# A change to a kernel

A Trainium2 kernel in Tile. Each change is traced through the code before it is run; then its result is given, and at the end why.

## The inputs

From the reference program:

~~~python
D_MODEL = 2048
BATCH = 1
SEQ = 1024
DEPTH = 1
GMLP_CHUNK = 128
GMLP_GROUPS = 4
GMLP_GROUP_DIM = 128
GMLP_WIDTH = GMLP_GROUPS * GMLP_GROUP_DIM
DN_HEADS = 8
DN_HEAD_DIM = 128
DN_WIDTH = DN_HEADS * DN_HEAD_DIM
DN_CONV = 4
DN_CHUNK = 64
XA_HEADS = 4
XA_HEAD_DIM = 128
XA_WIDTH = XA_HEADS * XA_HEAD_DIM
N_MEM = 256
MIX_WIDTH = GMLP_WIDTH + DN_WIDTH + XA_WIDTH
EPS = 1e-6
SEG_WIDTHS = (GMLP_WIDTH, GMLP_WIDTH, GMLP_WIDTH,
              DN_WIDTH, DN_WIDTH, DN_WIDTH, DN_WIDTH, DN_HEADS, DN_HEADS,
              XA_WIDTH, XA_WIDTH)
IN_WIDTH = sum(SEG_WIDTHS)
SPLIT_POINTS = tuple(sum(SEG_WIDTHS[:i + 1]) for i in range(len(SEG_WIDTHS) - 1))
kernel_name = "hybrid_gmlp_gated_deltanet_memxattn_block"
_drawn_inputs = setup_inputs
def setup_inputs(seed: int = 0) -> dict:
    key = jax.random.key(seed)
    ks = jax.random.split(key, 16)
    f32 = jnp.float32
    nrm = lambda k_, shp: jax.random.normal(k_, shp, f32)
    x = nrm(ks[0], (BATCH, SEQ, D_MODEL))
    mem = nrm(ks[1], (BATCH, N_MEM, D_MODEL))
    ln_g = 1.0 + 0.1 * nrm(ks[2], (DEPTH, D_MODEL))
    w_in = nrm(ks[3], (DEPTH, D_MODEL, IN_WIDTH)) * D_MODEL ** -0.5
    gmlp_ln_g = 1.0 + 0.1 * nrm(ks[4], (DEPTH, GMLP_WIDTH))
    gmlp_ln_b = 0.1 * nrm(ks[5], (DEPTH, GMLP_WIDTH))
    gmlp_ws = nrm(ks[6], (DEPTH, GMLP_GROUPS, GMLP_CHUNK, GMLP_CHUNK)) * GMLP_CHUNK ** -0.5
    gmlp_bs = 1.0 + 0.1 * nrm(ks[7], (DEPTH, GMLP_GROUPS, GMLP_CHUNK))
    conv_w = nrm(ks[8], (DEPTH, DN_CONV, 3 * DN_WIDTH)) * DN_CONV ** -0.5
    dn_a_log = jnp.log(jax.random.uniform(ks[9], (DEPTH, DN_HEADS), f32, minval=1.0, maxval=16.0))
    dt = jnp.exp(jax.random.uniform(ks[10], (DEPTH, DN_HEADS), f32,
                                    minval=math.log(1e-3), maxval=math.log(1e-1)))
    dn_dt_bias = dt + jnp.log(-jnp.expm1(-dt))
    dn_norm_g = 1.0 + 0.1 * nrm(ks[11], (DEPTH, DN_HEAD_DIM))
    mem_norm_g = 1.0 + 0.1 * nrm(ks[12], (DEPTH, D_MODEL))
    w_mem_kv = nrm(ks[13], (DEPTH, D_MODEL, 2 * XA_WIDTH)) * D_MODEL ** -0.5
    w_out = nrm(ks[14], (DEPTH, MIX_WIDTH, D_MODEL)) * MIX_WIDTH ** -0.5
    final_g = 1.0 + 0.1 * nrm(ks[15], (D_MODEL,))
    return {"x": x, "mem": mem, "ln_g": ln_g, "w_in": w_in,
            "gmlp_ln_g": gmlp_ln_g, "gmlp_ln_b": gmlp_ln_b, "gmlp_ws": gmlp_ws, "gmlp_bs": gmlp_bs,
            "conv_w": conv_w, "dn_a_log": dn_a_log, "dn_dt_bias": dn_dt_bias, "dn_norm_g": dn_norm_g,
            "mem_norm_g": mem_norm_g, "w_mem_kv": w_mem_kv, "w_out": w_out, "final_g": final_g}
def setup_inputs(seed=0):
    import zlib
    import numpy as np
    out = dict(_drawn_inputs(seed))
    spreads = {}
    factors = {'gmlp_ln_g': 4.471,
     'gmlp_ln_b': 4.129,
     'gmlp_bs': 3.209,
     'mem_norm_g': 8.0,
     'dn_norm_g': 3.029}
    for name, (base, spread) in spreads.items():
        noise = np.random.default_rng([zlib.crc32(name.encode()), seed]).standard_normal(out[name].shape)
        drawn = base * np.exp(spread * noise) if base else spread * noise
        out[name] = __import__('jax').numpy.asarray(drawn.astype(out[name].dtype))
    for name, factor in factors.items():
        out[name] = (out[name] * factor).astype(out[name].dtype)
    return out
~~~

## The kernel

This version passes the check below. Parts that the changes do not touch are left out, as marked.

~~~python
import heapq
import math
from contextlib import ExitStack, contextmanager
import concourse.bass as bass
import concourse.tile as tile
from concourse import mybir
from concourse._compat import with_exitstack
F32 = mybir.dt.float32
F32R = mybir.dt.float32r
AF = mybir.ActivationFunctionType
ALU = mybir.AluOpType
AX = mybir.AxisListType
PSUM = bass.MemoryType.PSUM
DRAM = bass.MemoryType.DRAM
P = 128
D = 2048
KT = D // P
NQ = 4
SEQ = 1024
HT = 512
NT = HT // P
NMEM = 256
GW, DW, XW = 512, 1024, 512
NG, NH, NX = 4, 8, 4
EPS = 1e-6
C_U, C_V, C_Z = 0, GW, 2 * GW
C_Q = 3 * GW
C_K = C_Q + DW
C_DV = C_K + DW
C_DZ = C_DV + DW
C_AB = C_DZ + DW
C_CQ = C_AB + 2 * NH
C_CZ = C_CQ + XW
KP = 4
NEG = -1.0e30
GELU_C = math.sqrt(2.0 / math.pi)
GELU_A = 0.044715
class Op:
    __slots__ = ("eng", "fn", "args", "kw", "cls", "idx", "cost", "lat", "nbytes", "lock", "n", "succ", "ready", "at")
class Engine:
    def __init__(self, plan, eng, ns):
        self.plan, self.eng, self.ns = plan, eng, ns
    def __getattr__(self, name):
        fn = getattr(self.ns, name)
        return lambda *a, **k: self.plan.add(self.eng, name, fn, a, k)
class Plan:
    SEEN = {"pe": 55.0, "act": 35.0, "dve": 35.0, "pool": 78.0, "sp": 60.0}
    SLACK = 600.0
    OVERLAP = {"pe": 0.0, "act": 90.0, "dve": 80.0, "pool": 50.0, "sp": 0.0}
    DMA_RATE = 300.0
    DMA_FIXED = 1300.0
    def __init__(self, nc):
        self.ops = []
        self.seen = {}
        self.heir = {}
        self.users = {}
        self.cls = 5.0
        self.gate = None
        self.pe = Engine(self, "pe", nc.tensor)
        self.act = Engine(self, "act", nc.scalar)
        self.dve = Engine(self, "dve", nc.vector)
        self.pool = Engine(self, "pool", nc.gpsimd)
        self.sp = Engine(self, "sp", nc.sync)
    @contextmanager
    def rank(self, cls):
        old, self.cls = self.cls, cls
        yield
        self.cls = old
    @contextmanager
    def behind(self, op):
        old, self.gate = self.gate, op
        yield
        self.gate = old
    def region(self, ap):
        name = ap.tensor.name
        step = list(ap.ap)
        if ap.space == PSUM:
            return name, 0, P, 1
        if ap.space == DRAM:
            return name, 0, 1, 1
        p0 = ap.offset // step[0][0]
        lo = ap.offset % step[0][0]
        at = {0}
        for s, n in step[1:-1]:
            at = {b + s * i for b in at for i in range(n)}
        s, n = step[-1]
        mask = 0
        for b in at:
            b0, b1 = (lo + b) >> 5, (lo + b + s * (n - 1)) >> 5
            mask |= ((1 << (b1 - b0 + 1)) - 1) << b0
        return name, p0, p0 + step[0][1], mask
    def add(self, eng, name, fn, args, kw):
        o = Op()
        o.eng, o.fn, o.args, o.kw, o.cls, o.idx = eng, fn, args, kw, self.cls, len(self.ops)
        o.succ, o.n, o.ready = [], 0, 0.0
        outs, ins = [], []
# ... lines 97 to 103 left out
        deps = set()
        if self.gate is not None:
            deps.add(self.gate)
        for write, aps in ((False, ins), (True, outs)):
            for ap in aps:
                key, p0, p1, mask = self.region(ap)
                log = self.seen.setdefault(key, [])
                keep = []
                for e in log:
                    q0, q1, m, w, op = e
                    if p0 < q1 and q0 < p1 and mask & m:
                        if (write or w) and op is not o:
                            deps.add(op)
                        if write and p0 <= q0 and q1 <= p1 and not m & ~mask:
                            continue
                    keep.append(e)
                keep.append((p0, p1, mask, write, o))
                self.seen[key] = keep
                if key in self.users:
                    self.users[key].append(o)
                    if write:
                        deps.update(self.users.get(self.heir[key], ()))
        for d in deps:
            d.succ.append(o)
        o.n = len(deps)
        self.ops.append(o)
        return o
    def price(self, o, name, outs, ins):
        out = outs[0]
        n = math.prod(out.shape[1:])
        both = [*outs, *ins]
        psum = any(i.space == PSUM for i in both)
        pointer = any(i.shape[-1] == 1 and math.prod(i.shape[1:]) == 1 for i in ins[1:])
        o.nbytes = o.lock = 0
        o.lat = 0.0
        if name == "dma_start":
            o.cost = 380.0 if o.eng == "sp" else 800.0
            rows = math.prod(out.shape[:-1])
            o.nbytes = max(4 * math.prod(out.shape), 512 * rows)
        elif o.eng == "pe":
            passes = 1 if ins[0].dtype == F32R else 2 if name == "transpose" else 4
            o.cost = max(13.3 + n / 2.4 * passes, 24.0 * out.shape[0] / 32 if out.shape[0] < P else 0.0)
            o.lat = 175.0
        elif o.eng == "act":
            o.cost = (165.0 if psum else 200.0) + 0.82 * n + (105.0 if pointer else 0.0)
            o.cost += 190.0 if "accum_out" in o.kw else 0.0
        elif o.eng == "dve":
            n = max([n] + [math.prod(i.shape[1:]) for i in ins])
            o.cost = (n + 151) / 0.96 + (60.0 if pointer and name == "scalar_tensor_tensor" else 0.0)
            o.lock = not psum and (name.startswith("tensor_") or name == "scalar_tensor_tensor")
            o.lock = o.lock and name != "tensor_reduce"
        else:
            o.lock = 1
            if name in ("memset", "affine_select"):
                o.cost = 100.0 + 0.83 * n * (1 if name == "memset" else 1.4)
            else:
                o.cost = 550.0 + 150.0 * (n - 1) if n < 8 else 200.0 + 2.1 * n
    def issue(self):
        free = dict.fromkeys(self.SEEN, 0.0)
        soon = {e: [] for e in free}
        now = {e: [] for e in free}
        held = {"dve": 0.0, "pool": 0.0}
        dma = 0.0
        for o in self.ops:
            if o.n == 0:
                heapq.heappush(soon[o.eng], (0.0, o.idx))
        left = len(self.ops)
        while left:
            best = None
            for e in free:
                if now[e]:
                    t = free[e]
                elif soon[e]:
                    t = max(free[e], soon[e][0][0])
                else:
                    continue
                if best is None or t < best[0]:
                    best = (t, e)
            t, e = best
            while soon[e] and soon[e][0][0] <= t:
                i = heapq.heappop(soon[e])[1]
                heapq.heappush(now[e], (self.ops[i].cls, i))
            o = self.ops[heapq.heappop(now[e])[1]]
            o.at = t
            left -= 1
            if o.lock:
                t = max(t, held["pool" if e == "dve" else "dve"])
            end = t + o.cost
            if o.lock:
                held[e] = end
            free[e] = end - min(self.OVERLAP[e], 0.5 * o.cost)
            done = end + o.lat
            if o.nbytes:
                dma = max(dma, end) + o.nbytes / self.DMA_RATE
                done = dma + self.DMA_FIXED
            for s in o.succ:
                if s.eng != e or o.nbytes:
                    when = done + self.SEEN[s.eng] + (self.SLACK if s.eng == "pe" else 0.0)
                elif e == "pe":
                    when = free[e]
                else:
                    when = end + 34.0
                s.ready = max(s.ready, when)
                s.n -= 1
                if s.n == 0:
                    heapq.heappush(soon[s.eng], (s.ready, s.idx))
        self.ops.sort(key=lambda o: (o.at, o.idx))
        for o in self.ops:
            o.fn(*o.args, **o.kw)
@with_exitstack
def kernel_body(
    ctx: ExitStack,
    tc: tile.TileContext,
    x: bass.AP,
    mem: bass.AP,
    ln_g: bass.AP,
    w_in: bass.AP,
    gmlp_ln_g: bass.AP,
    gmlp_ln_b: bass.AP,
    gmlp_ws: bass.AP,
    gmlp_bs: bass.AP,
    conv_w: bass.AP,
    dn_a_log: bass.AP,
    dn_dt_bias: bass.AP,
# ... lines 228 to 233 left out
):
    nc = tc.nc
    x, mem, w_in, out = x[0], mem[0], w_in[0], out[0]
    w_mem_kv, w_out, conv_w = w_mem_kv[0], w_out[0], conv_w[0]
    sb = ctx.enter_context(tc.tile_pool(name="sb", bufs=1))
    ps = ctx.enter_context(tc.tile_pool(name="ps", bufs=1, space=PSUM))
    dr = ctx.enter_context(tc.tile_pool(name="dr", bufs=1, space=DRAM))
    R = Plan(nc)
    V, S, G, PE, Q = R.dve, R.act, R.pool, R.pe, R.sp
    rank, behind = R.rank, R.behind
    def C(shape, name, dt=F32):
        return sb.tile(list(shape), dt, name=name, tag=name)[:]
    def DT(shape, name):
        return dr.tile(list(shape), F32, name=name, tag=name)[:]
    class Ring:
        def __init__(self, tag, n, shape, pool=sb, dt=F32):
            self.bufs = [pool.tile(list(shape), dt, name=f"{tag}{i}", tag=f"{tag}{i}")[:] for i in range(n)]
            self.i = 0
        def __call__(self):
            self.i += 1
            return self.bufs[(self.i - 1) % len(self.bufs)]
    class Slots:
        def __init__(self, tag, n, shape):
            self.tag, self.n, self.shape, self.names = tag, n, list(shape), []
        def __call__(self, dt=F32):
            i = len(self.names)
            t = sb.tile(self.shape, dt, name=f"{self.tag}_{i}", tag=self.tag, bufs=self.n)[:]
            self.names.append(t.tensor.name)
            R.users[t.tensor.name] = []
            R.heir[t.tensor.name] = self.names[i - self.n] if i >= self.n else None
            return t
    def bc(ap, n):
        return ap.unsqueeze(ap.ndim).to_broadcast(list(ap.shape) + [n])
    def rep(ap, n):
        return ap.unsqueeze(1).to_broadcast([ap.shape[0], n, ap.shape[1]])
    def tok(ap):
        return ap.rearrange("p (t c) -> p t c", c=P)
    ahq = [C([P, NT, 4, P], f"ahi{q}", F32R) for q in range(NQ)]
    alq = [C([P, NT, 4, P], f"alo{q}", F32R) for q in range(NQ)]
    ahi = [ahq[k // 4][:, :, k % 4] for k in range(KT)]
    alo = [alq[k // 4][:, :, k % 4] for k in range(KT)]
    wraw = Ring("wraw", 4, [P, HT])
    whi = Ring("whi", 5, [P, HT], dt=F32R)
    wlo = Ring("wlo", 5, [P, HT], dt=F32R)
    ring = {t: Slots(t, 4, [P, HT]) for t in ("kT", "qT", "vs", "kd", "ai")}
    ring |= {t: Slots(t, 2, [P, 2 * HT]) for t in ("inv", "gt")}
    ring["ut"] = Ring("ut", 2, [P, 2 * HT])
    ring["zg"] = Ring("zg", 4, [P, HT])
    ring["E"] = Ring("E", 2, [P, HT])
    ring["tn"] = Ring("tn", 4, [P, HT])
    ring["xr"] = Ring("xr", 2, [P, HT + 3])
    ring["hs"] = Ring("hs", 4, [P, 10, NT])
    jk = C([P, HT], "jk")
    small = Ring("small", 8, [P, 8])
    acc = [ps.tile([P, HT], F32, name=f"acc{i}", tag=f"acc{i}")[:] for i in range(4)]
    dnr = Ring("dn", 4, [P, HT], pool=ps)
    turn = {"acc": 0, "tp": 0}
    def main_bank():
        turn["acc"] += 1
        return acc[turn["acc"] % 2]
    def tpb():
        turn["tp"] += 1
        return acc[2 + turn["tp"] % 2]
    ident, ones, utri, mneg = (C([P, P], n) for n in ("ident", "ones", "utri", "mneg"))
    G.memset(ident, 0.0)
    G.affine_select(out=ident, in_=ident, compare_op=ALU.not_equal, fill=1.0, base=0,
                    pattern=[[-1, P]], channel_multiplier=1)
    G.memset(ones, 1.0)
    mhalf = C([P, 8], "mhalf")
    G.memset(mhalf, -0.5)
    def rsqrt_to(o, a):
        with rank(1):
            G.tensor_tensor(out=o, in0=a, in1=mhalf[:, : a.shape[1]], op=ALU.pow)
    def split_to(hi, lo, src, eng):
        S.copy(hi, src)
        eng.tensor_tensor(out=lo, in0=src, in1=hi, op=ALU.subtract)
    def raw_piece(src, cls=4):
        raw = wraw()
        v = raw if src.ndim == 2 else raw.rearrange("p (k c) -> p k c", k=src.shape[1])
        with rank(cls):
            Q.dma_start(v, src)
        return raw
    def split_piece(raw, eng):
        hi, lo = whi(), wlo()
        with rank(2):
            split_to(hi, lo, raw, eng)
        return hi, lo
    def w_piece(src, eng=None):
        return split_piece(raw_piece(src), eng or V)
    marks = []
    def mm(a, lhs, rhs, start, stop):
        with rank(9):
            return PE.matmul(a, lhs, rhs, start=start, stop=stop)
    def triple(a, l, r, start, stop):
        mm(a, l[0], r[0], start, False)
        mm(a, l[0], r[1], False, False)
        return mm(a, l[1], r[0], False, stop)
    def proj(w, c0, rhs, engs=None):
        n = math.prod(rhs(0)[0].shape[1:])
        a = main_bank()
        for kp in range(KT // KP):
            hi, lo = w_piece(
                w[kp * KP * P : (kp + 1) * KP * P, c0 : c0 + P].rearrange("(k p) c -> p k c", p=P),
                engs[kp % len(engs)] if engs else None,
            )
            hi, lo = tok(hi), tok(lo)
            for kk in range(KP):
                k = kp * KP + kk
                o = triple(a[:, :n], (hi[:, kk], lo[:, kk]), rhs(k), k == 0, k == KT - 1)
                if kk == 0:
                    marks.append(R.ops[-3])
        return a
    def ahl(k):
        return ahi[k], alo[k]
    def row_scale(xq):
        s = small()
        for c in range(4):
            S.activation(jk, xq[c], AF.Square, accum_out=s[:, c : c + 1])
        V.tensor_reduce(s[:, 4:5], s[:, 0:4], axis=AX.X, op=ALU.add)
        V.tensor_scalar(s[:, 4:5], s[:, 4:5], 1.0 / D, EPS, op0=ALU.mult, op1=ALU.add)
        rsqrt_to(s[:, 5:6], s[:, 4:5])
        return s[:, 5:6]
    def row_tiles(tag):
        return [b[:, i * HT : (i + 1) * HT] for b in (ring[tag](), ring[tag]()) for i in range(2)]
    mhl, mpair = [], []
    for i in range(KT // 2):
        h = ring[("kT", "qT")[i % 2]](F32R).rearrange("p (k n) -> p k n", k=2)
        l = ring[("vs", "kd")[i % 2]](F32R).rearrange("p (k n) -> p k n", k=2)
        mpair.append((h, l))
        mhl += [(h[:, j], l[:, j]) for j in range(2)]
    rows = C([P, P], "rows")
    mem_rows = [row_tiles("inv"), row_tiles("gt")]
    wv = []
    def load_mem(q):
        for mt in range(2):
            Q.dma_start(mem_rows[mt][q], mem[mt * P : (mt + 1) * P, q * HT : (q + 1) * HT])
    def load_wv(k):
        wv.append(raw_piece(w_mem_kv[k * P : (k + 1) * P, XW : 2 * XW], 5))
    load_mem(0)
    Q.dma_start(rows[0:96], conv_w.rearrange("k (c p) -> (k c) p", p=P))
    Q.dma_start(rows[96:112], ln_g[0].rearrange("(c p) -> c p", p=P))
    Q.dma_start(rows[112:128], mem_norm_g[0].rearrange("(c p) -> c p", p=P))
    load_wv(0)
    load_wv(1)
    load_mem(1)
    load_wv(2)
    load_wv(3)
    load_mem(2)
    load_mem(3)
    pt = dnr()
    PE.transpose(pt[:, 0:P], rows, ident)
    gcol = C([P, 32], "gcol")
    V.tensor_copy(gcol, pt[:, 96:128])
    cw = C([P, 96], "cw")
    V.tensor_scalar(cw, pt[:, 0:96], 0.5, None, op0=ALU.mult)
    def spread_mem(q, mt):
        tp = tpb()
        for k in range(4):
            PE.transpose(tp[:, k * P : (k + 1) * P], mem_rows[mt][q][:, k * P : (k + 1) * P], ident)
        hg = ring["tn"]()
        V.tensor_tensor(out=tok(hg), in0=tok(tp), in1=bc(gcol[:, 16 + 4 * q : 20 + 4 * q], P), op=ALU.mult)
        sl = slice(mt * P, (mt + 1) * P)
        for k in range(0, 4, 2):
            h, l = mpair[(4 * q + k) // 2]
            split_to(h[:, :, sl], l[:, :, sl], tok(hg)[:, k : k + 2], V)
    gb = [ring["zg"]() for _ in range(4)]
    x_rows = {}
    def load_x(tt, tag, after=(None,) * 4):
        x_rows[tt] = row_tiles(tag)
        for c in range(4):
            with behind(after[c] or R.gate):
                Q.dma_start(x_rows[tt][c], x[tt * P : (tt + 1) * P, c * HT : (c + 1) * HT])
    def prep(tt, put):
        xq = x_rows[tt]
        r = row_scale(xq)
        for q in range(NQ):
            V.scalar_tensor_tensor(xq[q], xq[q], r, gb[q], op0=ALU.mult, op1=ALU.mult)
            tp = tpb()
            for k in range(4):
                PE.transpose(tp[:, k * P : (k + 1) * P], xq[q][:, k * P : (k + 1) * P], ident)
            put(q, tok(tp))
    def put0(tt):
        def put(q, tp):
            split_to(ahq[q][:, tt], alq[q][:, tt], tp, V)
        return put
    vmark = []
    aa = [main_bank(), main_bank()]
    for k in range(KT):
        if k % 4 == 0:
            for mt in range(2):
                spread_mem(k // 4, mt)
        if k >= 4:
            load_wv(k)
        w = split_piece(wv[k], (G, V)[k % 2])
        for mt in range(2):
            sl = slice(mt * P, (mt + 1) * P)
            triple(aa[mt], (mhl[k][0][:, sl], mhl[k][1][:, sl]), w, k == 0, k == KT - 1)
        vmark.append(R.ops[-1])
    load_x(0, "ut", vmark[2:6])
    for c in range(4):
        with behind(vmark[6 + c]):
            Q.dma_start(gb[c], ln_g[0, c * HT : (c + 1) * HT].partition_broadcast(P))
    rm = []
    rm_d = DT([2, P, 1], "rmd")
    for mt in range(2):
        rm.append(C([P, 1], f"rm{mt}"))
        V.tensor_copy(rm[mt], row_scale(mem_rows[mt]))
        Q.dma_start(rm_d[mt], rm[mt])
    rmb = ring["E"]()[:, 0:NMEM]
    Q.dma_start(rmb, rm_d.rearrange("m p o -> (m p o)").partition_broadcast(P))
    kv_d = DT([2, NX, P, 2, NMEM], "kvd")
    for mt in range(2):
        t = [ring["ai"](F32R) for _ in range(2)]
        S.activation(t[0], aa[mt], AF.Copy, scale=rm[mt])
        V.scalar_tensor_tensor(t[1], aa[mt], rm[mt], t[0], op0=ALU.mult, op1=ALU.subtract)
        for i in range(2):
            Q.dma_start(
                kv_d[1, :, :, i, mt * P : (mt + 1) * P].rearrange("h p e -> p h e"),
                tok(t[i]).bitcast(F32),
            )
    load_x(1, "inv", vmark[11:15])
    prep(0, put0(0))
    for h in range(NX):
        a = proj(w_mem_kv, h * P, lambda k: mhl[k], (G, V))
        kf = ring["xr"]()[:, 0:NMEM]
        V.tensor_tensor(out=kf, in0=a[:, :NMEM], in1=rmb, op=ALU.mult)
        t = ring["ai"](F32R).rearrange("p (s m) -> p s m", s=2)
        split_to(t[:, 0], t[:, 1], kf, V)
        Q.dma_start(kv_d[0, h], t.bitcast(F32))
        if h < 2:
            load_x(2 + h, ("gt", "ut")[h], marks[-4:])
        if h > 0:
            prep(h, put0(h))
    R.gate = marks[5]
    G.affine_select(out=utri, in_=ones, compare_op=ALU.is_ge, fill=0.0, base=0,
                    pattern=[[1, P]], channel_multiplier=-1)
    G.memset(mneg, 0.0)
    G.affine_select(out=mneg, in_=mneg, compare_op=ALU.is_ge, fill=NEG, base=0,
                    pattern=[[1, P]], channel_multiplier=-1)
    rows2 = C([9, P], "rows2")
    Q.dma_start(rows2[0:4], gmlp_ln_g[0].rearrange("(c p) -> c p", p=P))
    Q.dma_start(rows2[4:8], gmlp_ln_b[0].rearrange("(c p) -> c p", p=P))
    Q.dma_start(rows2[8:9], dn_norm_g)
    dtb = C([P, NH], "dtb")
    Q.dma_start(dtb, dn_dt_bias[0].partition_broadcast(P))
    nal = C([P, NH], "nal")
    Q.dma_start(nal, dn_a_log[0].partition_broadcast(P))
    S.activation(nal, nal, AF.Exp)
    V.tensor_scalar(nal, nal, -1.0, None, op0=ALU.mult)
    pt = dnr()
    PE.transpose(pt[:, 0:9], rows2, ident[0:9, 0:9])
    col2 = C([P, 9], "col2")
    V.tensor_scalar(col2[:, 0:8], pt[:, 0:8], 0.25, None, op0=ALU.mult)
    V.tensor_scalar(col2[:, 8:9], pt[:, 8:9], 0.5, None, op0=ALU.mult)
    abf = ring["E"]()[:, 0 : KT * 16].rearrange("p (k c) -> p k c", c=16)
    Q.dma_start(abf, w_in[:, C_AB : C_AB + 16].rearrange("(k p) c -> p k c", p=P))
    abw = C([P, KT * 32 + 96], "abw", F32R)
    V.tensor_scalar(abw[:, KT * 32 :], ident[:, 0:96], 0.0, None, op0=ALU.mult)
    abv = abw[:, 0 : KT * 32].rearrange("p (k c) -> p k c", c=32)
    S.copy(abv[:, :, 0:16], abf)
    V.tensor_tensor(out=abv[:, :, 16:32], in0=abf, in1=abv[:, :, 0:16], op=ALU.subtract)
    halo = C([P, 24, 3], "halo")
    G.memset(halo, 0.0)
# ... lines 497 to 500 left out
    G.memset(tblk[0:64], 0.0)
    for u in ring["ut"].bufs:
        G.memset(u, 0.0)
    wsT = [C([P, P], f"wsT{g}") for g in range(NG)]
    bt = [C([P, P], f"bt{g}") for g in range(NG)]
    bsb = ring["E"]()
    Q.dma_start(bsb, gmlp_bs[0].rearrange("g t -> (g t)").partition_broadcast(P))
    V.tensor_scalar(bsb, bsb, 0.25, None, op0=ALU.mult)
    wt = tok(ring["E"]())
    Q.dma_start(wt, gmlp_ws[0].rearrange("g t s -> t g s"))
    tp = dnr()
    for g in range(NG):
        PE.transpose(tp[:, g * P : (g + 1) * P], wt[:, g], ident)
    for g in range(NG):
        V.tensor_tensor(out=wsT[g], in0=tp[:, g * P : (g + 1) * P], in1=utri, op=ALU.mult)
    tp = dnr()
    for g in range(NG):
        sl = slice(g * P, (g + 1) * P)
        PE.matmul(tp[:, sl], ones, wsT[g], start=True, stop=True)
        V.scalar_tensor_tensor(bt[g], tp[:, sl], col2[:, 4 + g : 5 + g], bsb[:, sl], op0=ALU.mult, op1=ALU.add)
    R.gate = None
    mix_d = [[DT([P, HT], f"mixd{h}_{k}") for k in range(KT)] for h in range(2)]
    hT_d = DT([KT, P, HT], "hTd")
    wide = [acc[2], acc[3], acc[0], acc[1]]
    def put1(tt):
        def put(q, tp):
            t = ring["tn"]()
            S.copy(t, tp.rearrange("p t c -> p (t c)"))
            Q.dma_start(hT_d[4 * q : 4 * q + 4, :, tt * P : (tt + 1) * P].rearrange("k p n -> p k n"), tok(t))
        return put
    def refill(src, k, eng, raw=None):
        if raw is None:
            raw = wraw()
        Q.dma_start(raw, src[k])
        split_to(ahi[k], alo[k], tok(raw), eng)
    def wide_banks():
        i = turn["acc"] % 2
        return [acc[2], acc[3], acc[1 - i], acc[i]]
    def half(hf):
        def project(c0):
            return proj(w_in, c0, ahl)
        def store_mix(k, t):
            Q.dma_start(mix_d[hf][k], t)
        def tanh_gate(a, o):
            t = ring["tn"]()
            with rank(1):
                S.activation(t, a, AF.Tanh, scale=0.5)
                V.scalar_tensor_tensor(o, t, 1.0, a, op0=ALU.add, op1=ALU.mult)
        def to_tokens(src):
            tp = tpb()
            for tt in range(NT):
                PE.transpose(tp[:, tt * P : (tt + 1) * P], src[:, tt * P : (tt + 1) * P], ident)
            return tok(tp)
        def gelu2(a, o):
            t = ring["tn"]()
            with rank(1):
                S.copy(o, a)
                S.activation(t, a, AF.Square)
            V.scalar_tensor_tensor(t, t, 1.0 / GELU_A, o, op0=ALU.add, op1=ALU.mult)
            S.activation(t, t, AF.Tanh, scale=GELU_A * GELU_C)
            V.scalar_tensor_tensor(o, t, 1.0, o, op0=ALU.add, op1=ALU.mult)
        vk = [ring[tag]() for tag in ("ai", "ai", "kd", "kd")]
        aa = wide_banks()
        for k in range(KT):
# ... lines 565 to 567 left out
            for tt in range(NT):
                sl = slice(tt * P, (tt + 1) * P)
                triple(aa[tt], (ahi[k][:, tt], alo[k][:, tt]), w, k == 0, k == KT - 1)
        for tt in (2, 3, 0, 1):
            gelu2(aa[tt], vk[tt])
        for tt in range(NT):
            s = small()
# ... lines 575 to 578 left out
            rsqrt_to(m[:, 2:3], m[:, 1:2])
            V.tensor_scalar(vk[tt], vk[tt], m[:, 0:1], m[:, 2:3], op0=ALU.subtract, op1=ALU.mult)
        for g in range(NG):
            u = ring["qT"]()
            gelu2(project(C_U + g * P), u)
            if hf == 0:
                with behind(marks[-4]):
                    load_x(NT + g, ("inv", "gt")[g % 2])
                    prep(NT + g, put1(g))
            z = ring["kT"]()
            tanh_gate(project(C_Z + g * P), z)
            V.tensor_tensor(out=z, in0=z, in1=u, op=ALU.mult)
            d = tpb()
            for tt in range(NT):
                PE.matmul(d[:, tt * P : (tt + 1) * P], vk[tt][:, g * P : (g + 1) * P], wsT[g],
                          start=True, stop=True)
            V.scalar_tensor_tensor(tok(u), tok(d), col2[:, g : g + 1], rep(bt[g], NT), op0=ALU.mult, op1=ALU.add)
            V.tensor_tensor(out=u, in0=u, in1=z, op=ALU.mult)
            store_mix(g, u)
        sm = 1.0 / math.sqrt(P)
        mkT, mv = [], []
        for i in range(NX // 2):
            for j, (tag, to) in enumerate((("gt", mkT), ("inv", mv))):
                t = ring[tag](F32R).rearrange("p (h s m) -> p h s m", h=2, s=2)
                G.dma_start(t, kv_d[j, 2 * i : 2 * i + 2].rearrange("h p s m -> p h s m"))
                to += [t[:, 0], t[:, 1]]
        for h in range(NX):
            cq = [ring["kT"](F32R) for _ in range(2)]
            with rank(1):
                split_to(*cq, project(C_CQ + h * P), V)
# ... lines 609 to 646 left out
        NU = NT * NH
# ... lines 648 to 660 left out
        tp = tpb()
        for tt in range(NT):
# ... lines 663 to 716 left out
        def sumsq(o, src):
            for tt in range(NT):
                S.activation(jk[:, 0:P], src[:, tt], AF.Square, accum_out=o[:, tt : tt + 1])
        def qk(h, q, k, hs, gt):
            qt = to_tokens(q)
            sumsq(hs[:, 0], qt)
# ... lines 723 to 760 left out
            return kd, ai
        def inverse(gt, n, cls):
            gd = ring["inv"]()[0:32].rearrange("p (a b) -> p a b", b=32)
            gv = gt.rearrange("p h t i -> p (h t) i")
# ... lines 765 to 788 left out
        def levels(gt, tdr, udr):
            NB = 2 * NT
# ... lines 791 to 828 left out
            return ut
        def scan_step(i, h, tt, q, k, kd, hs, ai, u, vs):
            s = st[h]
            sl = slice(tt * P, (tt + 1) * P)
# ... lines 833 to 939 left out
            def product(tt, k, i, w):
                sl = slice(tt * P, (tt + 1) * P)
                triple(aa[tt], (ahi[k][:, tt], alo[k][:, tt]), w, i == 0, i == KT - 1)
# ... lines 943 to 958 left out
_INS = ['x', 'mem', 'ln_g', 'w_in', 'gmlp_ln_g', 'gmlp_ln_b', 'gmlp_ws', 'gmlp_bs', 'conv_w', 'dn_a_log',
        'dn_dt_bias', 'dn_norm_g', 'mem_norm_g', 'w_mem_kv', 'w_out', 'final_g']
_OUTS = [((1, 1024, 2048), 'float32')]
def kernel(**inputs):
# ... lines 963 to 968 left out
    arrays, args = {}, []
    for name in _INS:
        a = _np.ascontiguousarray(inputs[name])
        arrays[f"in_{name}_dram"] = a
        args.append(nc.dram_tensor(f"in_{name}_dram", a.shape, _mybir.dt.from_np(a.dtype), kind="ExternalInput").ap())
    for i, (shape, dtype) in enumerate(_OUTS):
        dt = _mybir.dt.from_np(_np.dtype(dtype))
        args.append(nc.dram_tensor(f"out_{i}_dram", shape, dt, kind="ExternalOutput").ap())
# ... lines 977 to 982 left out
~~~

## The check

Each version is built for the chip and then run in the instruction-level simulator with its race detector on. The run must end, and the outputs must be finite and agree with the reference within bounds. A version can fail by a data race, a semaphore race, a deadlock, NaN or inf, wrong values, a read of memory that it has not written, or a refusal by the build. The simulator fills memory that was never written with NaN and refuses most reads of bytes that still belong to an earlier tile. Tile gives a tile its slot at its first write; tiles of one tag take their slots in the order in which the code first writes them, while other ready work may be reordered; a deadlock over slots is found when the kernel is built.

## Change 1, to the kernel above

~~~diff
--- before.py
+++ after.py
@@ -272,9 +272,15 @@
     alq = [C([P, NT, 4, P], f"alo{q}", F32R) for q in range(NQ)]
     ahi = [ahq[k // 4][:, :, k % 4] for k in range(KT)]
     alo = [alq[k // 4][:, :, k % 4] for k in range(KT)]
-    wraw = Ring("wraw", 4, [P, HT])
-    whi = Ring("whi", 5, [P, HT], dt=F32R)
-    wlo = Ring("wlo", 5, [P, HT], dt=F32R)
+    wraw = Ring("wraw", 2, [P, 2 * HT])
+    whi = Ring("whi", 2, [P, 2 * HT], dt=F32R)
+    wlo = Ring("wlo", 2, [P, 2 * HT], dt=F32R)
+    kvraw = [*wraw.bufs]
+    kvhi, kvlo = [*whi.bufs], [*wlo.bufs]
+    for r in (wraw, whi, wlo):
+        r.bufs = [b[:, i * HT : (i + 1) * HT] for b in r.bufs for i in range(2)]
+    whi.bufs.append(C([P, HT], "whi4", F32R))
+    wlo.bufs.append(C([P, HT], "wlo4", F32R))
     ring = {t: Slots(t, 4, [P, HT]) for t in ("kT", "qT", "vs", "kd", "ai")}
     ring |= {t: Slots(t, 2, [P, 2 * HT]) for t in ("inv", "gt")}
     ring["ut"] = Ring("ut", 2, [P, 2 * HT])
@@ -287,7 +293,7 @@
     small = Ring("small", 8, [P, 8])
     acc = [ps.tile([P, HT], F32, name=f"acc{i}", tag=f"acc{i}")[:] for i in range(4)]
     dnr = Ring("dn", 4, [P, HT], pool=ps)
-    turn = {"acc": 0, "tp": 0}
+    turn = {"acc": 0, "tp": 0, "dn": 0}
     def main_bank():
         turn["acc"] += 1
         return acc[turn["acc"] % 2]
@@ -354,61 +360,64 @@
         rsqrt_to(s[:, 5:6], s[:, 4:5])
         return s[:, 5:6]
     def row_tiles(tag):
-        return [b[:, i * HT : (i + 1) * HT] for b in (ring[tag](), ring[tag]()) for i in range(2)]
-    mhl, mpair = [], []
-    for i in range(KT // 2):
-        h = ring[("kT", "qT")[i % 2]](F32R).rearrange("p (k n) -> p k n", k=2)
-        l = ring[("vs", "kd")[i % 2]](F32R).rearrange("p (k n) -> p k n", k=2)
-        mpair.append((h, l))
-        mhl += [(h[:, j], l[:, j]) for j in range(2)]
-    rows = C([P, P], "rows")
-    mem_rows = [row_tiles("inv"), row_tiles("gt")]
-    wv = []
+        if tag in ("inv", "gt", "ut"):
+            return [b[:, i * HT : (i + 1) * HT] for b in (ring[tag](), ring[tag]()) for i in range(2)]
+        return [ring[tag]() for _ in range(4)]
+    gb = [ring["zg"]() for _ in range(4)]
+    kvraw += [ring["ut"]() for _ in range(2)]
+    mem_rows = [row_tiles("kT"), row_tiles("qT")]
+    x_rows = {}
     def load_mem(q):
         for mt in range(2):
             Q.dma_start(mem_rows[mt][q], mem[mt * P : (mt + 1) * P, q * HT : (q + 1) * HT])
-    def load_wv(k):
-        wv.append(raw_piece(w_mem_kv[k * P : (k + 1) * P, XW : 2 * XW], 5))
-    load_mem(0)
-    Q.dma_start(rows[0:96], conv_w.rearrange("k (c p) -> (k c) p", p=P))
-    Q.dma_start(rows[96:112], ln_g[0].rearrange("(c p) -> c p", p=P))
-    Q.dma_start(rows[112:128], mem_norm_g[0].rearrange("(c p) -> c p", p=P))
-    load_wv(0)
-    load_wv(1)
-    load_mem(1)
-    load_wv(2)
-    load_wv(3)
-    load_mem(2)
-    load_mem(3)
-    pt = dnr()
-    PE.transpose(pt[:, 0:P], rows, ident)
-    gcol = C([P, 32], "gcol")
-    V.tensor_copy(gcol, pt[:, 96:128])
-    cw = C([P, 96], "cw")
-    V.tensor_scalar(cw, pt[:, 0:96], 0.5, None, op0=ALU.mult)
-    def spread_mem(q, mt):
-        tp = tpb()
-        for k in range(4):
-            PE.transpose(tp[:, k * P : (k + 1) * P], mem_rows[mt][q][:, k * P : (k + 1) * P], ident)
-        hg = ring["tn"]()
-        V.tensor_tensor(out=tok(hg), in0=tok(tp), in1=bc(gcol[:, 16 + 4 * q : 20 + 4 * q], P), op=ALU.mult)
-        sl = slice(mt * P, (mt + 1) * P)
-        for k in range(0, 4, 2):
-            h, l = mpair[(4 * q + k) // 2]
-            split_to(h[:, :, sl], l[:, :, sl], tok(hg)[:, k : k + 2], V)
-    gb = [ring["zg"]() for _ in range(4)]
-    x_rows = {}
+    def load_kv(k):
+        Q.dma_start(kvraw[k % 4], w_mem_kv[k * P : (k + 1) * P])
     def load_x(tt, tag, after=(None,) * 4):
         x_rows[tt] = row_tiles(tag)
         for c in range(4):
             with behind(after[c] or R.gate):
                 Q.dma_start(x_rows[tt][c], x[tt * P : (tt + 1) * P, c * HT : (c + 1) * HT])
-    def prep(tt, put):
+    mrow = C([16, P], "mrow")
+    with rank(2):
+        load_mem(0)
+        S.dma_start(mrow, mem_norm_g[0].rearrange("(c p) -> c p", p=P))
+        for c in range(4):
+            S.dma_start(gb[c][0:1], ln_g[0:1, c * HT : (c + 1) * HT])
+        for k in range(4):
+            load_kv(k)
+            if k == 1:
+                load_mem(1)
+    load_x(0, "vs")
+    va, ka = dnr.bufs[0:2], acc
+    flip = dnr.bufs[2:4]
+    def spare():
+        turn["dn"] = 1 - turn["dn"]
+        return flip[turn["dn"]]
+    pt = spare()
+    PE.transpose(pt[:, 0:16], mrow, ident[0:16, 0:16])
+    gcol = C([P, 16], "gcol")
+    with rank(1):
+        V.tensor_copy(gcol, pt[:, 0:16])
+    for c in range(4):
+        pt = spare()
+        PE.matmul(pt, ones[0:1], gb[c][0:1], start=True, stop=True)
+        S.copy(gb[c], pt)
+    def spread_mem(q):
+        h, l = (ring[t](F32R).rearrange("p (k n) -> p k n", k=4) for t in ("gt", "inv"))
+        for mt in range(2):
+            tp = spare()
+            for k in range(4):
+                PE.transpose(tp[:, k * P : (k + 1) * P], mem_rows[mt][q][:, k * P : (k + 1) * P], ident)
+            sl = slice(mt * P, (mt + 1) * P)
+            with rank(2):
+                split_to(h[:, :, sl], l[:, :, sl], tok(tp), V)
+        return h, l
+    def prep(tt, put, bank):
         xq = x_rows[tt]
         r = row_scale(xq)
         for q in range(NQ):
             V.scalar_tensor_tensor(xq[q], xq[q], r, gb[q], op0=ALU.mult, op1=ALU.mult)
-            tp = tpb()
+            tp = bank()
             for k in range(4):
                 PE.transpose(tp[:, k * P : (k + 1) * P], xq[q][:, k * P : (k + 1) * P], ident)
             put(q, tok(tp))
@@ -416,60 +425,78 @@
         def put(q, tp):
             split_to(ahq[q][:, tt], alq[q][:, tt], tp, V)
         return put
-    vmark = []
-    aa = [main_bank(), main_bank()]
+    rm = []
+    kvmark = []
     for k in range(KT):
         if k % 4 == 0:
-            for mt in range(2):
-                spread_mem(k // 4, mt)
+            mh, ml = spread_mem(k // 4)
         if k >= 4:
-            load_wv(k)
-        w = split_piece(wv[k], (G, V)[k % 2])
+            with rank(3):
+                load_kv(k)
+        hi, lo = kvhi[k % 2], kvlo[k % 2]
+        with rank(2):
+            S.activation(hi, kvraw[k % 4], AF.Copy, scale=gcol[:, k : k + 1])
+            V.scalar_tensor_tensor(lo, kvraw[k % 4], gcol[:, k : k + 1], hi, op0=ALU.mult, op1=ALU.subtract)
+        kk = k % 4
         for mt in range(2):
             sl = slice(mt * P, (mt + 1) * P)
-            triple(aa[mt], (mhl[k][0][:, sl], mhl[k][1][:, sl]), w, k == 0, k == KT - 1)
-        vmark.append(R.ops[-1])
-    load_x(0, "ut", vmark[2:6])
-    for c in range(4):
-        with behind(vmark[6 + c]):
-            Q.dma_start(gb[c], ln_g[0, c * HT : (c + 1) * HT].partition_broadcast(P))
-    rm = []
-    rm_d = DT([2, P, 1], "rmd")
+            triple(va[mt], (mh[:, kk, sl], ml[:, kk, sl]), (hi[:, XW:], lo[:, XW:]), k == 0, k == KT - 1)
+        for h in range(NX):
+            sl = slice(h * P, (h + 1) * P)
+            triple(ka[h][:, :NMEM], (hi[:, sl], lo[:, sl]), (mh[:, kk], ml[:, kk]), k == 0, k == KT - 1)
+        kvmark.append(R.ops[-1])
+        if k in (0, 3):
+            with behind(kvmark[-1]):
+                load_mem(2 + k // 3)
+        if k == 2:
+            load_x(1, "kd", kvmark[2:3] * 4)
+        if k == 5:
+            prep(0, put0(0), spare)
+            for mt in range(2):
+                rm.append(C([P, 1], f"rm{mt}"))
+                V.tensor_copy(rm[mt], row_scale(mem_rows[mt]))
+        if k == 9:
+            prep(1, put0(1), spare)
+            load_x(2, "kT", (kvmark[7], kvmark[8], kvmark[8], kvmark[9]))
+        if k == 13:
+            load_x(3, "qT", (kvmark[10], kvmark[11], kvmark[11], kvmark[12]))
+            prep(2, put0(2), spare)
+    kv_d = DT([2, NX, P, 2, NMEM], "kvd")
+    dg = ring["E"]()[:, 0:NMEM]
+    rmb = ring["E"]()[:, 0:NMEM]
     for mt in range(2):
-        rm.append(C([P, 1], f"rm{mt}"))
-        V.tensor_copy(rm[mt], row_scale(mem_rows[mt]))
-        Q.dma_start(rm_d[mt], rm[mt])
-    rmb = ring["E"]()[:, 0:NMEM]
-    Q.dma_start(rmb, rm_d.rearrange("m p o -> (m p o)").partition_broadcast(P))
-    kv_d = DT([2, NX, P, 2, NMEM], "kvd")
+        V.tensor_scalar(dg[:, mt * P : (mt + 1) * P], ident, rm[mt], None, op0=ALU.mult)
+    pt = spare()
+    PE.matmul(pt[:, 0:NMEM], ones, dg, start=True, stop=True)
+    S.copy(rmb, pt[:, 0:NMEM])
+    with rank(1):
+        kfs = []
+        for h in range(NX):
+            kf = ring["tn"]()[:, 0:NMEM]
+            V.tensor_tensor(out=kf, in0=ka[h][:, :NMEM], in1=rmb, op=ALU.mult)
+            kfs.append(kf)
     for mt in range(2):
         t = [ring["ai"](F32R) for _ in range(2)]
-        S.activation(t[0], aa[mt], AF.Copy, scale=rm[mt])
-        V.scalar_tensor_tensor(t[1], aa[mt], rm[mt], t[0], op0=ALU.mult, op1=ALU.subtract)
+        S.activation(t[0], va[mt], AF.Copy, scale=rm[mt])
+        V.scalar_tensor_tensor(t[1], va[mt], rm[mt], t[0], op0=ALU.mult, op1=ALU.subtract)
         for i in range(2):
             Q.dma_start(
                 kv_d[1, :, :, i, mt * P : (mt + 1) * P].rearrange("h p e -> p h e"),
                 tok(t[i]).bitcast(F32),
             )
-    load_x(1, "inv", vmark[11:15])
-    prep(0, put0(0))
+    prep(3, put0(3), spare)
     for h in range(NX):
-        a = proj(w_mem_kv, h * P, lambda k: mhl[k], (G, V))
-        kf = ring["xr"]()[:, 0:NMEM]
-        V.tensor_tensor(out=kf, in0=a[:, :NMEM], in1=rmb, op=ALU.mult)
-        t = ring["ai"](F32R).rearrange("p (s m) -> p s m", s=2)
-        split_to(t[:, 0], t[:, 1], kf, V)
+        t = ring["vs"](F32R).rearrange("p (s m) -> p s m", s=2)
+        split_to(t[:, 0], t[:, 1], kfs[h], V)
         Q.dma_start(kv_d[0, h], t.bitcast(F32))
-        if h < 2:
-            load_x(2 + h, ("gt", "ut")[h], marks[-4:])
-        if h > 0:
-            prep(h, put0(h))
-    R.gate = marks[5]
+    R.gate = kvmark[-1]
     G.affine_select(out=utri, in_=ones, compare_op=ALU.is_ge, fill=0.0, base=0,
                     pattern=[[1, P]], channel_multiplier=-1)
     G.memset(mneg, 0.0)
     G.affine_select(out=mneg, in_=mneg, compare_op=ALU.is_ge, fill=NEG, base=0,
                     pattern=[[1, P]], channel_multiplier=-1)
+    rows = C([96, P], "rows")
+    Q.dma_start(rows, conv_w.rearrange("k (c p) -> (k c) p", p=P))
     rows2 = C([9, P], "rows2")
     Q.dma_start(rows2[0:4], gmlp_ln_g[0].rearrange("(c p) -> c p", p=P))
     Q.dma_start(rows2[4:8], gmlp_ln_b[0].rearrange("(c p) -> c p", p=P))
@@ -480,6 +507,10 @@
     Q.dma_start(nal, dn_a_log[0].partition_broadcast(P))
     S.activation(nal, nal, AF.Exp)
     V.tensor_scalar(nal, nal, -1.0, None, op0=ALU.mult)
+    pt = dnr()
+    PE.transpose(pt[:, 0:96], rows, ident[0:96, 0:96])
+    cw = C([P, 96], "cw")
+    V.tensor_scalar(cw, pt[:, 0:96], 0.5, None, op0=ALU.mult)
     pt = dnr()
     PE.transpose(pt[:, 0:9], rows2, ident[0:9, 0:9])
     col2 = C([P, 9], "col2")
@@ -504,8 +535,10 @@
     wsT = [C([P, P], f"wsT{g}") for g in range(NG)]
     bt = [C([P, P], f"bt{g}") for g in range(NG)]
     bsb = ring["E"]()
-    Q.dma_start(bsb, gmlp_bs[0].rearrange("g t -> (g t)").partition_broadcast(P))
-    V.tensor_scalar(bsb, bsb, 0.25, None, op0=ALU.mult)
+    Q.dma_start(bsb[0:1], gmlp_bs[0:1].rearrange("o g t -> o (g t)"))
+    tp = dnr()
+    PE.matmul(tp, ones[0:1], bsb[0:1], start=True, stop=True)
+    V.tensor_scalar(bsb, tp, 0.25, None, op0=ALU.mult)
     wt = tok(ring["E"]())
     Q.dma_start(wt, gmlp_ws[0].rearrange("g t s -> t g s"))
     tp = dnr()
@@ -584,7 +617,7 @@
             if hf == 0:
                 with behind(marks[-4]):
                     load_x(NT + g, ("inv", "gt")[g % 2])
-                    prep(NT + g, put1(g))
+                    prep(NT + g, put1(g), tpb)
             z = ring["kT"]()
             tanh_gate(project(C_Z + g * P), z)
             V.tensor_tensor(out=z, in0=z, in1=u, op=ALU.mult)
~~~

### Trace

1. Hunks in order.
 - Hunk 1: `wraw`, `whi`, `wlo` become two [P, 1024] tiles each, viewed whole as `kvraw`, `kvhi`, `kvlo` and as halves by the rings, plus `whi4` and `wlo4`.
 - Hunk 2: `turn` gains "dn".
 - Hunk 3: mem rows move to tags kT and qT, x tile 0 to vs (x tiles 1 to 3 go to kd, kT and qT in hunk 4), and `kvraw` gains both `ut` buffers. `mrow`, the matmul broadcast of `gb` and `spare` are new; `gcol` and `spread_mem` are rewritten.
 - Hunk 4: one loop makes K and V together in `va` (dn0, dn1) and `ka` (acc0–3). The preps of x tiles 0 to 2 are placed inside it, that of x tile 3 after it, and `rmb` comes from a matmul.
 - Later hunks: `cw` moves, `bsb` is broadcast by a matmul, and `prep` takes a bank argument.

2. Do the half views hide overlaps from the planner? `region` keys on the tensor name and builds a column mask from `lo = ap.offset % step[0][0]`. A half starting at column 512 sets bits 16–31, and a whole tile sets 0–31. A later `wraw()` write therefore meets the earlier `kvraw` reads. The fifth `whi` and `wlo` buffers keep the ring depth. Slot bytes are unchanged: 2×4 KiB against 4×2 KiB for `wraw`, and 10 KiB for each of the others. Net growth is `mrow` at 512 B less 64 B of `gcol`. The total cannot be formed from the printed lines.

3. PSUM. `va` is dn0 and dn1, `flip` is dn2 and dn3, and `ka` is all four acc banks, eight in all. Does anything else land in a bank with an open group? Inside the loop every transpose takes `spare()`, and no `main_bank`, `tpb` or `dnr()` call occurs there. Each group has one bank: `va[mt]` is 512 columns, and `ka[h][:, :NMEM]` is 256. Start at k=0 and stop at k=15 each occur once per bank. The Trainium skill's PSUM page warns that a second first matmul in a bank clears the other group's bits, and no second group shares a bank here. Afterwards `dnr()` begins at dn0, whose write is ordered after the `va` reads by the region log.

4. Arithmetic. Formerly the gain multiplied mem; now `hi` and `lo` hold w·g with `scale=gcol[:, k : k + 1]`. The contraction index p of chunk k carries `mem_norm_g[k*128+p]`, and column k of the transposed `mrow` is exactly that. For V, lhsT is `mh[:, kk, sl]` [128,128] and rhs is `hi[:, XW:]` [128,512]. For K, lhsT is `hi[:, sl]` and rhs is `mh[:, kk]` [128,256]. These match the old columns XW:2XW for V and h*P for K. `rm` is still computed from raw mem rows and applied once to each result. Values agree.

5. New broadcasts. `gb[c][0:1]` is written by the scalar-queue DMA. The matmul `ones[0:1]` × `gb[c][0:1]` gives every row of [128,512], and `S.copy(gb[c], pt)` then overwrites row 0 after that read. `dg` is the diagonal of `rm`, both 128-column halves are written, and `ones` times it gives rm[m] on all partitions. `bsb` follows the same form. Operands start at partition 0 and outputs are PSUM, read only by ACT or DVE. The 16-row and 96-row transposes use `ident[0:16, 0:16]` and `ident[0:96, 0:96]`, which match. No unwritten bytes are read here.

6. Trips over the kv ring. k=0..3 load wraw0, wraw1, ut0, ut1. At k=4 `load_kv(4)` targets wraw0 after its reads at k=0, and at k=15 ut1 follows k=11. `kvhi[k % 2]` at k=2 waits for the matmuls of k=0. `ut` is later zeroed by `G.memset(u, 0.0)`, after those reads in the log.

7. Slots of gt and inv. Each q makes one [P, 1024] tile of each, with two slots. q=2 at k=8 inherits from q=0, whose users (the k=0..3 triples) are already in `R.users`. q=3 at k=12 inherits from q=1 (k=4..7). Closed by `deps.update(self.users.get(self.heir[key], ()))`.

8. Slots of kT. `mem_rows[0]` is kT_0..3. At k=9 `load_x(2, "kT", ...)` makes kT_4..7. kT_7 inherits from kT_3, which is `mem_rows[0][3]`. Its users at that moment are the load and the Square from k=5. The transposes of `spread_mem(3)` are only added at k=12. So the planner has no edge from those transposes to the write of kT_7. Could that DMA be issued before them, making the slot wait on a later read?

9. The DMA is gated by `kvmark[9]`. One k costs about 6×227 + 12×120 = 2.8 µs of PE. Ten of them, plus the q1 and q2 spreads (about 1 µs each) and preps 0 and 1 (about 2 µs each), put `kvmark[9]` near 34 µs after the first product.
 The mt=0 transposes of q=3 need the mem load (behind `kvmark[3]`, about 12 µs) and the flip bank two uses back, which is `prep(1)` q=2. Squares share `jk`, so they run in program order: x0, mem, then x1. The x1 Squares start at about 18 µs at the earliest and end near 22, with the rank-2 activations between them. The four prep steps then cost DVE about 1.4 µs each plus `lo` work, so q=2's bank frees at about 26–29 µs. Transposes are class 5 and beat the class-9 matmuls once ready.

10. The q=3 transposes for mt=0 are thus estimated several microseconds before the write of kT_7. Emission follows `o.at`, so the read precedes the takeover. Were it inverted, the transposes do not depend on x tile 2 at all: their banks wait for `prep(1)` only. No cycle follows directly, though an in-order SP queue could add one. The margin is an estimate, not a printed edge.

11. The other tiles. kT_4..6 inherit q=0..2, whose transposes were added at k=0, 4 and 8. `load_x(3, "qT")` at k=13 follows `spread_mem(3)`. The second use of vs, for the K split, follows `prep(0)`. kd and ai have no heirs yet. All these are recorded before use.

12. `marks`: the printed later uses are `marks[-4]` after a `project`, which appends four. Ring E shifts its position, but region logs order reuse. `cw` is now written in the gated setup, and its readers lie in left-out lines. Whether left-out lines read `gcol[:, 0:16]` as ln_g cannot be seen; x is already multiplied by `gb`.

13. Cross-engine order of the Plan rests on Tile's own dependencies, and the new DMAs on the scalar queue carry tracked tiles. Legality: the ACT queue is a hardware-descriptor issuer, and these are plain fp32 copies without a cast.

14. Weighing: arithmetic, banks, operands and first writes all close. The riskiest access is x tile 2's last quarter taking the slot of `mem_rows[0][3]`, held back by `kvmark[9]` and by the estimate of step 9 rather than by an edge. A slot deadlock there is the only named failure. The forecast is that the version passes.

Verdict before the run: it passes the check (chance of passing: 77 in 100).

### Result

The version deadlocked.

~~~text
DeadlockException: Deadlock detected!
Tile kT_7_148 (needed by I-904, InstDMACopy from kernel.py::212) is waiting for a slot of tag 'kT' of pool 'sb' (bufs=4); all of that tag's slots are held by kT_3_122, kT_4_145, kT_5_146, kT_6_147.
If the tiles on a line above must be live at the same time, raise bufs= for their tag or give some of them another tag.
  line 1010, in kernel: with _tile.TileContext(nc) as tc:
~~~

## Trying a fix

Step 8 found it. The message's kT_7_148, first written by I-904, is the last quarter of `load_x(2, "kT", ...)`; holder kT_3_122 is `mem_rows[0][3]`, beside kT_4_145, kT_5_146 and kT_6_147 in the four slots. The call must follow `spread_mem(3)`.

~~~diff
--- before.py
+++ after.py
@@ -458,4 +458,5 @@
         if k == 9:
             prep(1, put0(1), spare)
+        if k == 12:
             load_x(2, "kT", (kvmark[7], kvmark[8], kvmark[8], kvmark[9]))
         if k == 13:
~~~

At k=12 `spread_mem(3)` has already recorded its transposes in `R.users`, so the write of the last kT quarter gains edges from them. `prep(2)` at k=13 still follows the load, and qT, vs, gt and inv inherit recorded users. No tile or byte is added. The changed issue order may expose another slot wait, and left-out readers of `gcol` or a fault hidden by the failed build remain possible, which keeps the chance below certainty. Chance of passing: 84 in 100.

The patched version passed the check.

The run confirms that the slot wait is gone and that no second fault shows in the check; the patched version was not run on a chip. The patch cures the fault and keeps the early load's four gates. Of the four writes that the call adds, only the last quarter's needs to come after `spread_mem(3)`; the first three inherit from tiles whose users were already recorded at k=9. Another mend would record `spread_mem(3)` after `spread_mem(2)` and before the load at k=9, with its two tiles kept under other names until k=12.

## Why change 1 failed

The rule comes from the line `deps.update(self.users.get(self.heir[key], ()))`: a slot's new writer is ordered only after users of the outgoing tile that are already logged. Before the change the mem rows lay in inv and gt, and `load_x(1, "inv", vmark[11:15])` and `load_x(2 + h, ...)` stood after the whole k loop, so all reads by `spread_mem` and `row_scale` were logged first.

On a chip. The build stops while the instructions are being ordered, so no program exists and nothing reaches a chip.

The trace in hindsight. Step 8 stated the gap, and steps 9 and 10 then closed it with a time estimate. They assumed that the order by `o.at` would fall the safe way and that, if inverted, "No cycle follows directly". Step 10 also admitted that an in-order SP queue could add one, then left it. The build refutes the conclusion that the slot is freed in time. The message names the holder `kT_3_122` but not what its remaining reads waited for, so it does not show by which path the circle closed.

The estimate in step 9 is incomplete. It counts the q2 spread toward `kvmark[9]`, but its time for the freed bank leaves out `spread_mem(2)`. That call is added at k=8, between `prep(0)` and `prep(1)`; it takes both `flip` banks, and its splits wait on the k=0..3 users of the old gt and inv slots. A sum of rough costs could not stand in for a missing edge. Step 14 then listed "first writes" among what closes, although step 8 had left one without its edge.

The cheap test was to compare code positions: the call at `k == 9` precedes the one that adds the last mem transposes at k=12. The patched version moves the load behind them within the k=12 trip and passes.

To carry over. When a change to this planner reuses a tag's slot, check that every use of the outgoing tile is added to the plan before the new tile's first write; an edge missing from `users` is not replaced by an estimated time, nor by a gate that does not itself imply those reads.
